# A change to a kernel

A Trainium2 kernel in raw Bass. Each change is traced through the code before it is run; then its result is given, and at the end why.

## The inputs

From the reference program:

~~~python
D_MODEL = 1024
BATCH = 1
SEQ = 256
DEPTH = 1
CHUNK = 64
D_POOL = D_MODEL // 2
POOL_WINDOWS = (2, 4, 8, 16)
POOL_GROUPS = len(POOL_WINDOWS)
POOL_GROUP_DIM = D_POOL // POOL_GROUPS
D_CONV = D_MODEL // 2
CONV_WIDTH = 3
D_IN = D_POOL + 3 * D_CONV + 2 * D_MODEL
N_KEYS = 128
N_EXPERTS = N_KEYS * N_KEYS
PEER_HEADS = 8
PEER_QUERY_DIM = 256
PEER_HALF = PEER_QUERY_DIM // 2
PEER_TOPK = 16
PEER_TOKEN_BLOCK = 128
RMS_EPS = 1e-6
A_HEADS = 8
A_HEAD_DIM = 128
IDX_HEADS = 8
IDX_DIM = 64
TOPK_MAX = 256
Q_BLOCK = 128
REL_BUCKETS = 32
REL_MAX_DIST = 128
B_HEADS = 8
B_HEAD_DIM = D_MODEL // B_HEADS
B_CHUNK = 64
C_HEADS = 4
C_QK_DIM = 256
C_V_DIM = 512
C_CHUNK = 128
N_GROUPS = 4
EXPERTS_PER_GROUP = 8
N_EXPERTS_2 = N_GROUPS * EXPERTS_PER_GROUP
EXPERT_TOPK = 2
D_EXPERT = 512
EPS = 1e-6
A_WIDTH = A_HEADS * A_HEAD_DIM
B_WIDTH = B_HEADS * B_HEAD_DIM
C_QK_WIDTH = C_HEADS * C_QK_DIM
C_V_WIDTH = C_HEADS * C_V_DIM
N_IN = sum(IN_SPLITS)
_drawn_inputs = setup_inputs
def setup_inputs(seed=0):
    out = dict(first_inputs(seed))
    for name, value in second_inputs(seed + 1).items():
        if name != "x":
            out[name + "_2"] = value
    return out
def setup_inputs(seed=0):
    import zlib
    import numpy as np
    out = dict(_drawn_inputs(seed))
    spreads = {}
    factors = {'pool_scale': 2.871,
     'rel_bias_2': 2.79,
     'norm2_g_2': 3.129,
     'hgrn_norm_g_2': 8.0,
     'router_group_b_2': 8.0,
     'router_expert_b_2': 8.0}
    for name, (base, spread) in spreads.items():
        noise = np.random.default_rng([zlib.crc32(name.encode()), seed]).standard_normal(out[name].shape)
        drawn = base * np.exp(spread * noise) if base else spread * noise
        out[name] = jnp.asarray(drawn.astype(out[name].dtype))
    for name, factor in factors.items():
        out[name] = (out[name] * factor).astype(out[name].dtype)
    return out
~~~

## The kernel

This version passes the check below. Parts that the changes do not touch are left out, as marked.

~~~python
from collections import Counter
from contextlib import ExitStack
import numpy as np
import concourse.bass as bass
from concourse import mybir
F32 = mybir.dt.float32
F32R = mybir.dt.float32r
U32 = mybir.dt.uint32
I32 = mybir.dt.int32
ALU = mybir.AluOpType
ACT = mybir.ActivationFunctionType
AX = mybir.AxisListType
# ... lines 13 to 31 left out
        self.sem, self.n, self.seen = sem, 0, Counter()
    def up(self, ins, by=1):
        ins.then_inc(self.sem, by)
        self.n += by
        return ins
    def turn(self, who, times=1):
        self.seen[who] += times
        return self.sem, self.seen[who]
class Chain:
    def __init__(self, e, sem):
        self.e, self.sem, self.n = e, sem, 0
# ... lines 43 to 46 left out
class Chunk:
    def __init__(self, n, src, ring):
        self.n, self.src, self.slot = n, src, n % RING
        self.ap = ring[self.slot][:, :]
        self.parts, self.ada, self.raw = [], None, False
# ... lines 52 to 58 left out
class Weights:
    def __init__(self, ring, sem, tag):
# ... lines 61 to 63 left out
        self.lo = {"V": sem("lo_v" + tag), "G": sem("lo_g" + tag)}
        self.ada = sem("ada" + tag)
        self.chunks, self.ada_steps, self.hi_count, self.lo_count = [], 0, 0, Counter()
        self.through = {}
    def chunk(self, src):
        c = Chunk(len(self.chunks), src, self.ring)
        self.chunks.append(c)
# ... lines 71 to 77 left out
    def ada_pair(self, src):
        pair = [self.chunk(s) for s in halves(src)]
        for c in pair:
            self.ada_steps += 4
            c.ada = self.ada_steps
        return pair
    def split(self, parts, bufs, srcs, engines, cut):
        for src in srcs:
            c = self.chunk(src)
            for q in range(2):
# ... lines 88 to 99 left out
                parts.append(p)
                c.parts.append(p)
class Splitting:
# ... lines 103 to 123 left out
    def take(self, e, who):
        self.taken[who] += 1
        upto = self.taken[who] - 1 + PARTS
        if who == "act":
            self.scalar(e, upto)
        elif who == "pe":
            p = self.parts[self.taken[who] - 1]
            e.wait_ge(self.w.lo[p.eng], p.lo_number + 1)
            return p
        else:
            self.lows(e, who, upto)
class Banks:
    def __init__(self, ps, sem, tag, usable=tuple(range(8))):
# ... lines 137 to 174 left out
def lay_out(ctx, nc, a, out):
# ... lines 176 to 185 left out
    def ar(scope, n, dt=F32):
        m.tags += 1
        return scope.enter_context(nc.sbuf_tensor(f"t{m.tags}", [P, n], dt))[:, :]
    def split_bufs(scope):
        return [(ar(scope, 1024, F32R), ar(scope, 1024, F32R)) for _ in range(PARTS)]
    ring = [sb(f"ring{i}", HALF) for i in range(RING)]
    x_t = sb("x", 2048)
    m.grow = [sb(f"g{i}", 1024)[:, :] for i in range(4)]
# ... lines 194 to 196 left out
    m.mod_d = nc.dram_tensor("mod_scratch", [6, 1024], F32, kind="Internal").ap()
# ... lines 198 to 203 left out
    sig("d_x", "d_small", "d_const", "d_rr", "d_rb", "d_sk", "d_adab", "d_row0", "d_row1", "d_row2", "d_row3",
        "d_mod0", "d_mod1", "d_att", "d_rev", "d_hgrn", "d_ret", "d_moe", "d_out")
# ... lines 206 to 212 left out
    s, scope = Box(), ExitStack()
    m.s1 = s
    s.pgw, s.invc, s.pcs, s.cvw, s.adab = ar(scope, 512), ar(scope, 1024), ar(scope, 4), ar(scope, 12), ar(scope, 512)
    s.cs, s.csg, m.one = m.st[:, 16:24], m.st[:, 24:32], m.st[:, 32:33]
    s.hT = (r3(ar(scope, 2048, F32R), 8), r3(ar(scope, 2048, F32R), 8))
    s.hN_f = ar(scope, 2048)
    s.hN, s.sg = r3(s.hN_f, 2), r3(s.hN_f, 8)
# ... lines 220 to 223 left out
    s.zb, s.zv = (r3(ar(scope, 1024), 4) for _ in range(2))
    s.cy = s.zv
    s.abT = tuple(r3(ar(scope, 1024, F32R), 4) for _ in range(2))
    s.mT = r3(ar(scope, 2048), 8)
    s.tmp = r3(ar(scope, 512), 2)
    s.sp = Splitting(m.w, split_bufs(scope))
    s.msum, s.modr = ([ar(scope, 512) for _ in range(2)] for _ in range(2))
    s.ada = []
    for n in range(6):
        s.sp.expect(pair(a["w_in"], n), "G" if n in (0, 4) else "GV", "cols")
        s.ada.append(m.w.ada_pair(a["ada_w_2"][n]))
    s.sp.expect(pair(a["wbp"], 0), "GV", "wide")
    for n in range(6, 8):
        s.sp.expect(pair(a["w_in"], n), "GV", "cols")
        s.ada.append(m.w.ada_pair(a["ada_w_2"][n]))
    s.sp.expect(pair(a["wbc"], 0), "GV", "wide")
    s.wo = [[m.w.raw(src) for src in halves(a["w_out"][n])] for n in range(2)]
    scope.close()
    s, scope = Box(), ExitStack()
# ... lines 243 to 246 left out
    s.S = ar(scope, 2 * 16 * 128).rearrange("p (t h k) -> p t h k", t=2, h=16)
# ... lines 248 to 256 left out
    s.ab = [ar(scope, 256) for _ in range(2)]
# ... lines 258 to 260 left out
    inner = ExitStack()
    s.hT = (r3(ar(inner, 2048, F32R), 8), r3(ar(inner, 2048, F32R), 8))
    s.rb, s.ohb, s.rrs = ar(inner, 8), ar(inner, 512), ar(inner, 512)
    s.sp = Splitting(m.w, split_bufs(inner))
    s.sk_f = ar(inner, 2048)
# ... lines 266 to 277 stand in the diff
    s.hT = (r3(ar(scope, 2048, F32R), 8), r3(ar(scope, 2048, F32R), 8))
    s.mT = r3(ar(scope, 2048), 8)
    s.sg = r3(m.hold, 8)
    s.rel = ar(scope, 512)
    s.tmp = r3(s.rel, 2)
    s.sp = Splitting(m.w, split_bufs(scope))
    w2, wa, wb, wc = a["w_in_2"], a["w_branch_a_2"], a["w_branch_b_2"], a["w_branch_c_2"]
    def t_(eng, *ns):
        for n in ns:
            s.sp.expect(pair(w2, n), eng, "cols")
# ... lines 288 to 294 stand in the diff
    t_("GV", 15, 16, 17, 18), n_("GV", 19, 23, 20, 24, 21, 25, 22, 26), t_("GV", 31, 32)
    for n in range(4):
        s.sp.expect(pair(wc, n), "GV", "wide")
    s.wo = [m.w.raw(v) for n in range(2) for v in halves(a["w_out_2"][n])]
    at, inner = Box(), ExitStack()
    m.att = at
    at.aq_f, at.ak_f = ar(inner, 2048), ar(inner, 2048)
    at.aq, at.ak = r3(at.aq_f, 8), r3(at.ak_f, 8)
    at.iq = r3(ar(inner, 1024), 4)
    at.ikE, at.ikO = ar(inner, 256), ar(inner, 256)
    at.iw = r3(ar(inner, 16), 2)
    at.bias = [r3(ar(inner, 8 * 128), 8), r3(ar(inner, 8 * 256), 8)]
# ... lines 307 to 318 stand in the diff
    h, inner = Box(), ExitStack()
    m.hg = h
    h.bq, h.bk, h.bb, h.E, h.Gt = (ar(inner, 2048) for _ in range(5))
    h.bl = h.Gt
    h.bi_f, h.bg_f = ar(inner, 2048), ar(inner, 2048)
    h.bi, h.bg = r3(h.bi_f, 2), r3(h.bg_f, 2)
    h.acc = ar(inner, 2048)
    h.accx = h.E[:, 0:1024]
    h.masks = ar(inner, 8 * 128).bitcast(I32)
    h.lbt, h.hg, h.bls, h.sst = ar(inner, 40), ar(inner, 128), ar(inner, 8), ar(inner, 80)
    inner.close()
    sig("h_zero", "lb_diff", "lb_exp", "forget", "h_ln", "level", "level_exp", "factors", "cross_arg",
        "cross_exp", "cross", "f_ready", "h_sig", "h_ms", "h_root", "h_out")
    r, inner = Box(), ExitStack()
    m.rt = r
    r.cq, r.ck = ar(inner, 2048), ar(inner, 2048)
    r.ocT = r3(ar(inner, 16 * 256), 16)
    r.rt1, r.rt2 = ar(inner, 1024), ar(inner, 1024)
    r.at0, r.at1 = r3(ar(inner, 1024), 4), r3(ar(inner, 512), 4)
    r.cv = [r3(ar(inner, 1024), 2) for _ in range(2)]
    r.cg = [r3(ar(inner, 1024), 2) for _ in range(2)]
    r.oc = [r3(r.rt1, 2), r3(r.rt2, 2)]
    r.tab, r.cst = ar(inner, 1536), ar(inner, 40)
    r.sjunk = s.rel
    inner.close()
    scope.close()
    sig("rotated", "r_sum", "r_ms", "r_root", "cg_sig", "oc_hi", "oc_lo", "residual", "h3")
    o, scope = Box(), ExitStack()
    m.s4 = o
    o.hT_f = ar(scope, 2048)
    o.hT, o.junk = r3(o.hT_f, 8), o.hT_f[:, 0:1024]
    o.hNh, o.hNl = (r3(ar(scope, 2048, F32R), 2) for _ in range(2))
# ... lines 351 to 358 left out
    o.sgb = [ar(scope, 512) for _ in range(2)]
    o.hge = [ar(scope, 512) for _ in range(2)]
    o.hgT = [(r3(ar(scope, 512, F32R), 4), r3(ar(scope, 512, F32R), 4)) for _ in range(2)]
    bufs = split_bufs(scope)
    o.yg = [ar(scope, 1024) for _ in range(2)]
    o.ytmp = ar(scope, 512)
    sig("hn_hi", "hn_lo", "groups", "gate_max", "gate_exp", "gate_gap", "gate_exp2", "counted", "gates_done")
    def routed(w):
        sp = Splitting(w, bufs)
        for src, ex in ([("eg", 0), ("eu", 0)] + [(src, ex + (src != "ed")) for ex in range(32)
                                                  for src in ("eg", "eu", "ed") if ex + (src != "ed") < 32]):
            sp.expect(halves(a[src][ex]), "V" if sp.parts or w is not m.w else "G", "rows")
# ... lines 371 to 373 left out
        p.first, p.w, p.b, p.sp, p.who = first, w, b, sp, who
# ... lines 375 to 393 left out
def pe_cols(m, e, sp, key, xs):
    xh, xl = xs
    for half in range(2):
        ps = m.b.claim(e, sub(key, half))
        for j in range(2):
            p = sp.take(e, "pe")
            o = ps[:, j * 256:j * 256 + 256]
            for k in range(8):
                e.matmul(o, p.lo[:, k, :], xh[:, k, :], start=k == 0, stop=False)
            for k in range(8):
                e.matmul(o, p.hi[:, k, :], xl[:, k, :], start=False, stop=False)
            for k in range(8):
                ins = e.matmul(o, p.hi[:, k, :], xh[:, k, :], start=False, stop=k == 7)
            sp.through[p.n] = m.b.told(ins, sub(key, half))
            yield
def pe_rows(m, e, sp, key, xs):
    xh, xl = xs
    ps = [m.b.claim(e, sub(key, tt)) for tt in range(2)]
    for q in range(4):
        p = sp.take(e, "pe")
        for tt in range(2):
            rows = slice(tt * 128, tt * 128 + 128)
            for kk in range(2):
                k, w = 2 * q + kk, slice(kk * 512, kk * 512 + 512)
                e.matmul(ps[tt], xh[:, k, rows], p.hi[:, w], start=k == 0, stop=False)
                e.matmul(ps[tt], xl[:, k, rows], p.hi[:, w], start=False, stop=False)
                ins = e.matmul(ps[tt], xh[:, k, rows], p.lo[:, w], start=False, stop=k == 7)
            if tt or q == 3:
                sp.through[p.n] = m.b.told(ins, sub(key, tt))
        yield
def pe_block_pair(m, e, p, outs, xs, first, last):
    xh, xl = xs
    for j in range(2):
        cs = slice(j * 128, j * 128 + 128)
        for i, (w, y) in enumerate(((p.lo, xh), (p.hi, xl), (p.hi, xh))):
# ... lines 429 to 442 left out
def pe_ada(m, e, s, first, last, loads):
    def summed(n):
        ps = m.b.claim(e, ("mod", n))
        e.wait_ge(m.w.ada, s.ada[n - first][1].ada)
        e.matmul(ps[0:1, :], m.one, s.msum[n % 2], start=True, stop=False)
        e.wait_ge(*loads)
        m.b.told(e.matmul(ps[0:1, :], m.ident[0:12, n:n + 1], s.adab[0:12, :], start=False, stop=True), ("mod", n))
    for n in range(first, last):
        for k in range(8):
            if n > first and k == 3:
                summed(n - 1)
            yield
    yield
    yield
    summed(last - 1)
    yield
def pour(steps, n=2):
    for _ in range(n):
        next(steps, None)
def pe_mixers1(m, e):
    s, b = m.s1, m.b
    e.wait_ge(m.ones.sem, 1)
    ada = pe_ada(m, e, s, 0, 8, (m.d_small.sem, 32))
# ... lines 466 to 469 left out
    for key in "pcbv":
        for _ in pe_cols(m, e, s.sp, key, s.hT):
            pour(ada)
    for br in range(2):
        part = 0
        for n in range(2):
            for _ in pe_cols(m, e, s.sp, ("gate1", br, n), s.hT):
                pour(ada)
# ... lines 478 to 492 left out
        for q in range(4):
            ps, p = b.claim(e, ("br", br, q)), s.sp.take(e, "pe")
            ins = pe_block_pair(m, e, p, [ps[:, 0:256], ps[:, 256:512]], s.abT, True, True)
            s.sp.through[p.n] = b.told(ins, ("br", br, q))
            if br:
                pour(ada, 1)
    e.wait_ge(*m.merged.turn("pe"))
    for tt in range(2):
        pe_raw_out(m, e, "wo1", s.mT, s.wo, tt)
    pour(ada, 100)
def pe_retrieval(m, e):
# ... lines 504 to 510 left out
        for tt in range(2):
# ... lines 512 to 518 left out
    for n in range(4):
        for part, _ in enumerate(pe_cols(m, e, s.sp, ("q", n), s.hT)):
            if n and part == 0:
                scores(n - 1)
    scores(3)
# ... lines 524 to 537 stand in the diff
            v = s.gb[col % NGB]
            e.matmul(sums[tt][0], s.diag[col % 4], v[:, 1024:1536], start=first, stop=last)
            ins = e.matmul(sums[tt][1], s.diag[col % 4], v[:, 1536:2048], start=first, stop=last)
            b.told(ins, ("pick", col))
# ... lines 542 to 545 left out
def pe_merge(m, e, key, chunks, oT):
    for u, c in enumerate(chunks):
# ... lines 548 to 554 left out
def run(steps):
    for _ in steps:
        pass
def pe_attention(m, e):
# ... lines 559 to 562 left out
    run(pe_cols(m, e, s.sp, ("iq", 0), s.hT))
    run(pe_cols(m, e, s.sp, ("aq", 0), s.hT))
    e.wait_ge(*m.small_lo.turn("pe"))
    wh, wl = r3(t.wsh, 8), r3(t.wsl, 8)
    for key, rows, cols in (("ik", 128, slice(0, 128)), ("iwT", 8, slice(128, 136))):
        o = b.claim(e, key)[0:rows, 0:256]
        for k in range(8):
            e.matmul(o, wh[:, k, cols], s.hT[0][:, k, :], start=k == 0, stop=False)
            e.matmul(o, wh[:, k, cols], s.hT[1][:, k, :], start=False, stop=False)
            ins = e.matmul(o, wl[:, k, cols], s.hT[0][:, k, :], start=False, stop=k == 7)
# ... lines 573 to 580 left out
    for tt in range(2):
# ... lines 582 to 589 left out
    run(pe_cols(m, e, s.sp, ("aq", 1), s.hT))
    e.wait_ge(m.d_rev.sem, 256)
    for tt in range(2):
# ... lines 593 to 597 left out
    for n in range(2):
        run(pe_cols(m, e, s.sp, ("ak", n), s.hT))
    e.wait_ge(*b.taken(("aq", 1, 1)))
    e.wait_ge(*b.taken(("ak", 1, 1)))
    for tt in range(2):
        n = 128 * (tt + 1)
        qs = slice(tt * 128, tt * 128 + 128)
        for hp in range(4):
            ps = b.claim(e, ("logit", tt, hp))
            for j in range(2):
# ... lines 608 to 617 stand in the diff
        e.wait_ge(*m.att_p.turn("pe"))
        for k in range(tt + 1):
            for hq in range(2):
# ... lines 621 to 624 left out
        for hq in range(2):
# ... lines 626 to 628 left out
            for j in range(4):
                h = 4 * hq + j
                for k in range(tt + 1):
                    ins = e.matmul(ps[:, j * 128:j * 128 + 128], t.av[:, k, h * 128:h * 128 + 128],
# ... lines 633 to 637 left out
def pe_recurrence(m, e):
    s, h, b = m.s3, m.hg, m.b
    b3 = lambda ap: r3(ap, 8)
    for key in (("bf", 0), ("bf", 1), ("bq", 0), ("bq", 1)):
        run(pe_cols(m, e, s.sp, key, s.hT))
    def filling():
        for key in ("bi", "bg"):
            for n in range(2):
                yield from pe_rows(m, e, s.sp, (key, n), s.hT)
        for n in range(2):
            yield from pe_cols(m, e, s.sp, ("gate2", "b", n), s.hT)
# ... lines 649 to 662 left out
    for lv in range(7):
        for hf in range(2):
            e.wait_ge(*m.factors.turn("pe"))
            products(lv, hf, h.Gt, h.Gt)
            pour(filler, 1)
    pour(filler, 2)
# ... lines 669 to 678 left out
    for tt in range(2):
# ... lines 680 to 690 left out
    run(filler)
# ... lines 692 to 696 left out
def pe_retention(m, e):
    s, r, b = m.s3, m.rt, m.b
    for key in (("cq", 0), ("cq", 1), ("ck", 0), ("ck", 1)):
        run(pe_cols(m, e, s.sp, key, s.hT))
    def values(h):
        run(pe_rows(m, e, s.sp, ("cv", h), s.hT))
        run(pe_rows(m, e, s.sp, ("cg", h), s.hT))
# ... lines 704 to 723 left out
        for tt in range(2):
# ... lines 725 to 734 left out
    for n in range(2):
        run(pe_cols(m, e, s.sp, ("gate2", "c", n), s.hT))
    turn_back(3)
    ps = []
    for kq in range(4):
        i = kq % 2
        e.wait_ge(*m.oc_lo.turn("pe"))
        for q in range(4):
            p = s.sp.take(e, "pe")
            if kq == 0:
                ps += [b.claim(e, ("mc", 2 * q + j)) for j in range(2)]
            ins = pe_block_pair(m, e, p, [x[:, 0:256] for x in ps[2 * q:2 * q + 2]],
                                [x[:, 4 * i:4 * i + 4, :] for x in s.hT], kq == 0, kq == 3)
# ... lines 748 to 752 left out
    for tt in range(2):
        pe_raw_out(m, e, "wo3", s.mT, [s.wo[0:2], s.wo[2:4]], tt)
def pe_routing(m, e):
# ... lines 756 to 763 left out
    for tt in range(2):
        for k in range(8):
            ins = e.matmul(ps[:, tt * 36:tt * 36 + 36], o.hT[:, k, tt * 128:tt * 128 + 128], rw3[:, k, :],
# ... lines 767 to 778 left out
def pe_experts(m, e, p):
    o, b, sp = m.s4, p.b, p.sp
# ... lines 781 to 783 left out
    for k in range(8):
        for part, src in enumerate((o.hNh, o.hNl)):
# ... lines 786 to 805 left out
    def up(ex, between):
        rows = slice(ex // 8 * 128, ex // 8 * 128 + 128)
        for part in range(2):
            if part:
                between()
            ps = b.claim(e, ("up", ex, part))
            for q in range(4):
                w = sp.take(e, "pe")
                for kk in range(2):
                    k, cs = 2 * q + kk, slice(kk * 512, kk * 512 + 512)
                    e.matmul(ps, o.xg[0][:, k, rows], w.hi[:, cs], start=k == 0, stop=False)
                    e.matmul(ps, o.xg[1][:, k, rows], w.hi[:, cs], start=False, stop=False)
                    ins = e.matmul(ps, o.xg[0][:, k, rows], w.lo[:, cs], start=False, stop=k == 7)
                sp.through[w.n] = b.told(ins, ("up", ex, part))
# ... lines 820 to 825 left out
    def down(ex):
# ... lines 827 to 838 left out
        for k in range(4):
            w = sp.take(e, "pe")
# ... lines 841 to 850 left out
        for tt in range(2):
# ... lines 852 to 889 left out
    for tt in tiles:
# ... lines 891 to 900 left out
def act_cols(m, e, sp, key, dst, n, fn=ACT.Copy, off=None, free=()):
    for half in range(2):
        for j in range(2):
            sp.take(e, "act")
            if j:
                if half == 0 and free:
                    e.wait_ge(*free)
                d = dst[:, 4 * n + 2 * half:4 * n + 2 * half + 2, :]
                act_out(m, e, sub(key, half), d if off is None else d[:, :, off:off + 256], fn)
            yield
def act_rows(m, e, sp, key, dst, n, free=()):
    for q in range(4):
        sp.take(e, "act")
        if q == 3:
            if free:
                e.wait_ge(*free)
            for tt in range(2):
                e.wait_ge(*m.b.full(sub(key, tt)))
                m.b.emptied(e.activation(dst[:, tt, n * 512:n * 512 + 512], m.b.ap(sub(key, tt)), ACT.Copy), sub(key, tt))
        yield
def act_ada(m, e, s, first, last):
    def stored(n):
        i = n % 2
        d = (m.d_mod0, m.d_mod1)[i]
        e.wait_ge(*m.b.full(("mod", n)))
        e.wait_ge(d.sem, d.n)
        m.b.emptied(e.activation(s.modr[i][0:1, :], m.b.ap(("mod", n))[0:1, :], ACT.Copy), ("mod", n))
        e.wait_ge(*m.b.taken(("mod", n)))
        d.up(e.dma_start(m.mod_d[n // 2:n // 2 + 1, n % 2 * 512:n % 2 * 512 + 512], s.modr[i][0:1, :]), 16)
    for n in range(first, last):
        for k in range(8):
            if n > first and k == 6:
                stored(n - 1)
            yield
    yield
    yield
    yield
    stored(last - 1)
def act_row(m, e, d, i, src):
    d.up(e.dma_start(m.grow[i], src.partition_broadcast(P)), 16)
# ... lines 941 to 944 left out
def act_mixers1(m, e):
# ... lines 946 to 948 left out
    act_row(m, e, m.d_x, 0, a["g_mix"][0, :])
    m.d_small.up(e.dma_start(s.cs, a["c_2"]), 16)
    m.d_small.up(e.dma_start(s.adab[0:12, :], a["ada_b_2"].rearrange("o (n c) -> (o n) c", n=12)), 16)
# ... lines 952 to 954 left out
    act_turn_split(m, e, "hT1", s.hT[0], 8)
    for dst, src in ((s.pgw, a["pgw"]), (s.invc, a["cst"][:, C_INV:C_INV + 1024]), (s.pcs, a["pcs"]), (s.cvw, a["cvw"])):
        m.d_const.up(e.dma_start(dst, src), 16)
    act_row(m, e, m.d_const, 1, a["g_ffn"][0, :])
    act_row(m, e, m.d_const, 2, a["g_final"])
    e.wait_ge(m.d_small.sem, 32)
    m.silu_c.up(e.activation(s.csg, s.cs, ACT.Sigmoid))
    ada = act_ada(m, e, s, 0, 8)
    for key, dst, off in (("p", s.pp[0], 16), ("c", s.cu, 2), ("b", s.zb, 0), ("v", s.zv, 0)):
        for _ in act_cols(m, e, s.sp, key, dst, 0, off=off):
            pour(ada)
    for br in range(2):
# ... lines 967 to 971 left out
        for n in range(2):
            free = b.taken(("br", 0, 3)) if br and n == 0 else ()
            for _ in act_cols(m, e, s.sp, ("gate1", br, n), s.sg, n, ACT.Sigmoid, free=free):
                pour(ada)
# ... lines 976 to 984 left out
        for q in range(4):
            s.sp.take(e, "act")
            if br:
                pour(ada, 1)
    for tt in range(2):
        e.wait_ge(*b.taken(("wo1", tt, 1)))
        act_norm(m, e, m.x, s.pf_f, (tt,))
    pour(ada, 100)
def act_retrieval(m, e):
# ... lines 994 to 997 left out
    act_turn_split(m, e, "hT2", s.hT[0], 8)
    def scores(q):
        for tt in range(2):
# ... lines 1001 to 1005 left out
    for n in range(4):
        for part, _ in enumerate(act_cols(m, e, s.sp, ("q", n), s.qT, n)):
# ... lines 1008 to 1012 left out
    e.wait_ge(*b.taken("rr"))
    m.d_rr.up(e.dma_start(m.rr_d, s.rrs[0:8, :]), 16)
    expo(0, 0)
# ... lines 1016 to 1023 stand in the diff
    act_row(m, e, m.d_row1, 1, m.mod_d[1, :])
    act_row(m, e, m.d_row3, 3, m.mod_d[0, :])
    def gelu(c0):
        e.wait_ge(*m.dotted.turn("act"))
        m.gelu.up(e.activation(s.act[:, c0:c0 + 2], s.act[:, c0:c0 + 2], ACT.Gelu))
# ... lines 1029 to 1033 left out
        m.fin_sq.up(e.activation(s.junk, rows, ACT.Square, accum_out=ss[:, 1:2]))
# ... lines 1035 to 1037 left out
    for c0 in range(0, 256, 2):
        for begin, end, tt, q in PICK_PLAN:
            if begin <= c0 < end:
# ... lines 1041 to 1048 stand in the diff
        for col in range(c0, c0 + 2):
            if col >= 4:
                e.wait_ge(*b.full(("pick", col - 4)))
            m.diag.up(e.activation(s.diag[col % 4], m.ident, ACT.Copy, scale=s.wts[:, col:col + 1]))
        if c0 in (134, 254):
            finish(c0 // 200)
# ... lines 1055 to 1060 stand in the diff
    for tt in range(2):
        n = 128 * (tt + 1)
        for h in range(8):
            m.d_rev.up(e.dma_start(t.bias[tt][:, h, :], bass.AP(
# ... lines 1065 to 1067 left out
    run(act_cols(m, e, s.sp, ("aq", 0), t.aq, 0))
# ... lines 1069 to 1074 left out
    for tt in range(2):
        n = 128 * (tt + 1)
        for hp in range(4):
# ... lines 1078 to 1104 stand in the diff
        act_out(m, e, ("pv", tt, 1), r3(t.ak_f, 8)[:, 4:8, tt * 128:tt * 128 + 128], n=4)
def act_recurrence(m, e):
    s, h, b, a = m.s3, m.hg, m.b, m.a_in
    b3 = lambda ap: r3(ap, 8)
    m.d_hgrn.up(e.dma_start(h.masks, a["masks"]), 16)
    m.d_hgrn.up(e.dma_start(h.lbt[:, 0:8], a["hgrn_lb_raw_2"]), 16)
    m.d_hgrn.up(e.dma_start(h.hg, a["hgrn_norm_g_2"][0, :].partition_broadcast(P)), 16)
    run(act_cols(m, e, s.sp, ("bf", 0), b3(h.bk), 0, ACT.Sigmoid))
# ... lines 1113 to 1118 stand in the diff
    run(act_cols(m, e, s.sp, ("bq", 1), b3(h.bq), 1))
    def filling():
        for key, dst in (("bi", h.bi), ("bg", h.bg)):
            for n in range(2):
                yield from act_rows(m, e, s.sp, (key, n), dst, n)
        for n in range(2):
            free = b.taken(("ma", 3)) if n == 0 else ()
            yield from act_cols(m, e, s.sp, ("gate2", "b", n), s.sg, n, ACT.Sigmoid, free=free)
# ... lines 1127 to 1133 left out
    for lv in range(7):
        for hf in range(2):
            if lv < 6:
                decays(hf)
            pour(filler, 1)
    pour(filler, 2)
# ... lines 1140 to 1145 stand in the diff
    for tt in range(2):
        e.wait_ge(*b.full(("ho", tt, 1)))
        b.emptied(e.activation(oN[:, tt, 512:1024], b.ap(("ho", tt, 1)), ACT.Copy), ("ho", tt, 1))
    run(filler)
# ... lines 1150 to 1154 left out
def act_retention(m, e):
    s, r, b, a = m.s3, m.rt, m.b, m.a_in
    m.d_ret.up(e.dma_start(r.tab, a["cst"][:, C_COS:C_COS + 1536]), 16)
    for key, dst in (("cq", r.cq), ("ck", r.ck)):
        for n in range(2):
            run(act_cols(m, e, s.sp, (key, n), r3(dst, 8), n))
    def values(h):
        i = h % 2
        run(act_rows(m, e, s.sp, ("cv", h), r.cv[i], 0, free=b.full(("ro", h - 2, 1)) if h >= 2 else ()))
        for q in range(4):
            s.sp.take(e, "act")
        if h >= 2:
            e.wait_ge(*b.taken(("ro", h - 2, 1)))
        for tt in range(2):
            e.wait_ge(*b.full(("cg", h, tt)))
            m.cg_sig.up(e.activation(r.cg[i][:, tt, :], b.ap(("cg", h, tt)), ACT.Sigmoid))
# ... lines 1171 to 1178 left out
        for tt in range(2):
# ... lines 1180 to 1186 left out
    for n in range(2):
        free = m.merged.turn("act", 2) if n == 0 else ()
        run(act_cols(m, e, s.sp, ("gate2", "c", n), s.sg, n, ACT.Sigmoid, free=free))
    turn_back(3)
    def parted(kq):
# ... lines 1192 to 1194 left out
        e.wait_ge(*b.full(("gate2", "c", 1, 1) if kq < 2 else ("mc4", kq - 2, 3)))
        m.oc_hi.up(e.activation(s.hT[0][:, 4 * i:4 * i + 4, :], r.ocT[:, 4 * kq:4 * kq + 4, :], ACT.Copy))
    parted(0)
    parted(1)
    for kq in range(4):
        for q in range(4):
            s.sp.take(e, "act")
        if kq < 2:
            parted(kq + 2)
    for tt in range(2):
# ... lines 1205 to 1207 left out
    act_row(m, e, m.d_row0, 0, m.mod_d[5, :])
def act_routing(m, e):
# ... lines 1210 to 1213 left out
    for kp in (1, 3):
        act_out(m, e, ("hT4", kp), o.hT[:, 2 * kp:2 * kp + 2, :])
    m.hn_hi.up(e.activation(o.hNh, r3(m.hold, 2), ACT.Copy))
    m.run1.sp.scalar(e, PARTS)
def act_experts(m, e, p):
    o, b, sp = m.s4, p.b, p.sp
# ... lines 1220 to 1234 left out
    def up(ex):
        for part in range(2):
            if part:
                e.wait_ge(*b.full(("up", ex, 0)))
                if ex >= 2:
                    e.wait_ge(*b.taken(("up", ex - 2, 1)))
                b.emptied(e.activation(o.sgb[ex % 2], b.ap(("up", ex, 0)), ACT.Silu), ("up", ex, 0))
                if ex:
                    turned(ex - 1)
            for q in range(4):
                sp.take(e, "act")
    up(0)
    for ex in range(32):
# ... lines 1248 to 1251 left out
        for k in range(4):
            sp.take(e, "act")
# ... lines 1254 to 1282 left out
    for tt in range(2):
# ... lines 1284 to 1300 left out
    for tt in tiles:
# ... lines 1302 to 1312 left out
def dve_ada(m, e, s, first, last):
    for n in range(first, last):
        i = n % 2
        for k in range(8):
            c = s.ada[n - first][k // 4]
            w = r3(c.ap, 4)[:, k % 4, :]
            if k % 4 == 0:
                e.wait_ge(*m.w.ready(c))
            if k == 0:
                if n - 2 >= first:
                    e.wait_ge(*m.b.full(("mod", n - 2)))
                ins = e.tensor_scalar(s.msum[i], w, m.s1.csg[:, 0:1], None, ALU.mult)
            else:
                e.wait_ge(m.w.ada, c.ada - 4 + k % 4)
                ins = e.scalar_tensor_tensor(out=s.msum[i], in0=w, scalar=m.s1.csg[:, k:k + 1], in1=s.msum[i],
                                             op0=ALU.mult, op1=ALU.add)
            ins.then_inc(m.w.ada, 1)
            yield
    yield
    yield
    yield
# ... lines 1334 to 1346 left out
def dve_mixers1(m, e):
    s, b = m.s1, m.b
    dve_norm(m, e, m.x, m.grow[0], s.hN)
    dve_turn_split(m, e, "hT1", *s.hT, 8)
    e.wait_ge(*m.silu_c.turn("dve"))
    m.v(e.tensor_tensor(s.csg, s.csg, s.cs, ALU.mult))
    ada = dve_ada(m, e, s, 0, 8)
    for _ in range(16):
        s.sp.take(e, "V")
        pour(ada)
# ... lines 1357 to 1376 left out
    for br in range(2):
# ... lines 1378 to 1380 left out
        for part in range(8):
            s.sp.take(e, "V")
            pour(ada)
# ... lines 1384 to 1393 left out
        for q in range(4):
            s.sp.take(e, "V")
            e.wait_ge(*b.taken(("gate1", br, q // 2, q % 2)))
            dve_gated(m, e, ("br", br, q), s.mT, 2 * q, s.sg[:, 2 * q:2 * q + 2, :], s.tmp, br == 0, q == 3)
            if br:
                pour(ada, 1)
    for tt in range(2):
# ... lines 1401 to 1404 left out
        dve_norm(m, e, m.x, m.grow[1], r3(m.hold, 2), (tt,))
    pour(ada, 100)
# ... lines 1407 to 1484 left out
def dve_retrieval(m, e):
    s, b = m.s2, m.b
    dve_turn_split(m, e, "hT2", *s.hT, 8)
    now = iter(())
    for n in range(4):
        for part in range(4):
            if part == 0 and n in (1, 2):
                now = dve_picks(m, e, 0, n - 1)
# ... lines 1493 to 1500 stand in the diff
    def dots(c0):
        for col in range(c0, c0 + 2):
            g = s.gb[col % NGB]
# ... lines 1504 to 1507 left out
    def finish(tt):
# ... lines 1509 to 1515 left out
        m.fin_a.up(e.tensor_tensor(rows, xs, m.grow[2], ALU.mult))
# ... lines 1517 to 1525 left out
        m.v(e.scalar_tensor_tensor(out=rows, in0=rows, scalar=rr[:, 1:2], in1=m.grow[1], op0=ALU.mult, op1=ALU.mult))
        e.wait_ge(m.d_row3.sem, 16)
        m.finished.up(e.tensor_tensor(rows, rows, m.grow[3], ALU.add))
        m.v(e.scalar_tensor_tensor(out=xs, in0=xs, scalar=r[:, 0:1], in1=m.grow[2], op0=ALU.mult, op1=ALU.mult))
    dots(0)
    steps = {}
    for c0 in range(0, 256, 2):
        for begin, end, tt, q in PICK_PLAN:
            if begin <= c0 < end:
# ... lines 1535 to 1542 stand in the diff
        m.weighted.up(e.tensor_tensor(s.wts[:, c0:c0 + 2], s.wts[:, c0:c0 + 2], s.act[:, c0:c0 + 2], ALU.mult))
        if c0 in (134, 254):
            finish(c0 // 200)
def takes(e, sp, n):
    for _ in range(n):
        sp.take(e, "V")
def dve_attention(m, e):
    s, t, b = m.s3, m.att, m.b
    dve_turn_split(m, e, "hT3", *s.hT, 8)
    takes(e, s.sp, 4)
    e.wait_ge(*m.small_hi.turn("dve"))
    m.small_lo.up(e.tensor_tensor(t.wsl, t.wsm, t.wsh.bitcast(F32), ALU.subtract))
    takes(e, s.sp, 4)
# ... lines 1556 to 1558 left out
    for tt in range(2):
# ... lines 1560 to 1572 left out
        m.v(e.max(t.m8, sc))
        m.v(e.match_replace(sc2, t.m8, sc, -BIG))
        for _ in range(7):
# ... lines 1576 to 1587 stand in the diff
        L3 = r3(t.Ls[tt], 8)
        for hp in range(4):
            key = ("logit", tt, hp)
# ... lines 1591 to 1595 left out
            e.wait_ge(*b.taken(("logit", tt, hp)))
        mx = t.mx[:, 24 * tt:24 * tt + 8]
        m.v(e.scalar_tensor_tensor(out=L3, in0=free_dims(t.sc2[tt], [0, 8], [1, n]), scalar=-1e30, in1=L3,
# ... lines 1599 to 1613 stand in the diff
        dve_out(m, e, ("pv", tt, 0), r3(t.ak_f, 8)[:, 0:4, tt * 128:tt * 128 + 128], 4)
    for u in range(4):
        e.wait_ge(*b.taken(("gate2", "a", u // 2, u % 2)))
        dve_gated(m, e, ("ma", u), s.mT, 2 * u, s.sg[:, 2 * u:2 * u + 2, :], s.tmp, True)
def dve_recurrence(m, e):
# ... lines 1619 to 1621 left out
    takes(e, s.sp, 4)
# ... lines 1623 to 1629 left out
    takes(e, s.sp, 4)
# ... lines 1631 to 1638 left out
    takes(e, s.sp, 4)
# ... lines 1640 to 1642 left out
    takes(e, s.sp, 4)
# ... lines 1644 to 1679 left out
    for lv in range(7):
        for hf in range(2):
            scaled(lv, hf)
            if lv < 6:
                e.wait_ge(m.factors.sem, m.factors.n)
                decays(lv + 1, hf)
            kept(lv - 1 if lv else 7, done[lv + 1], done[lv], hf)
# ... lines 1687 to 1692 stand in the diff
    v8 = lambda ap: free_dims(ap, [256, 8], [0, 64])
    m.v(e.tensor_tensor(h.bls[:, 0:8], free_dims(lastc(0), [256, 8]), free_dims(lastc(1), [256, 8]), ALU.add))
    e.tensor_tensor(E4[:, :, 0, :], free_dims(h.bls[:, 0:8], [1, 8], [0, 64]), B4[:, :, 0, :], ALU.subtract)
# ... lines 1696 to 1698 left out
    takes(e, s.sp, 2)
# ... lines 1700 to 1708 left out
    for tt in range(2):
        e.wait_ge(*b.full(("ho", tt, 0)))
        b.emptied(e.tensor_copy(oN[:, tt, 0:512], b.ap(("ho", tt, 0))), ("ho", tt, 0))
    for tt in range(2):
# ... lines 1713 to 1718 left out
    takes(e, s.sp, 8)
# ... lines 1720 to 1725 left out
    for u in range(4):
        e.wait_ge(*b.taken(("gate2", "b", u // 2, u % 2)))
        dve_gated(m, e, ("mb", u), s.mT, 2 * u, s.sg[:, 2 * u:2 * u + 2, :], s.tmp, False, u == 3)
def dve_retention(m, e):
# ... lines 1730 to 1735 left out
    for key, src in (("cq", r.cq), ("ck", r.ck)):
        takes(e, s.sp, 8)
# ... lines 1738 to 1748 left out
    def values(h):
        i = h % 2
        takes(e, s.sp, 8)
        for tt in range(2):
# ... lines 1753 to 1763 left out
    for h in range(4):
# ... lines 1765 to 1769 left out
        ms, sq, r_, t_ = (r.cst[:, 8 * q:8 * q + 2] for q in range(1, 5))
# ... lines 1771 to 1773 left out
        dve_inv_sqrt(m, e, r_, sq, ms, t_)
        if h >= 2:
            e.wait_ge(*b.full(("oc", h - 2, 1)))
        for tt in range(2):
# ... lines 1778 to 1781 left out
    takes(e, s.sp, 8)
    turn_back(3)
    def parted(kq):
        i = kq % 2
        hi, lo = (t[:, 4 * i:4 * i + 4, :] for t in s.hT)
# ... lines 1787 to 1791 left out
    for kq in range(4):
        for q in range(4):
            s.sp.take(e, "V")
            for j in range(2 if kq == 3 else 0):
                key, d, g = ("mc", 2 * q + j), s.mT[:, 2 * q + j, :], s.sg[:, 2 * q + j, :]
                e.wait_ge(*b.full(key))
                e.wait_ge(*b.taken(("gate2", "c", q // 2, q % 2)))
# ... lines 1799 to 1808 left out
    for tt in range(2):
        for n in range(2):
            key, xs = ("wo3", tt, n), m.x[:, tt, n * 512:n * 512 + 512]
            e.wait_ge(*b.full(key))
            b.emptied(e.tensor_tensor(s.rel, b.ap(key), m.grow[0][:, n * 512:n * 512 + 512], ALU.mult), key)
# ... lines 1814 to 1819 left out
        dve_norm(m, e, m.x, m.grow[1], hN, (tt,))
        e.wait_ge(m.normed.sem, m.normed.n)
        m.h3.up(e.tensor_tensor(hN[:, tt, :], hN[:, tt, :], m.grow[2], ALU.add))
# ... lines 1823 to 1836 left out
def dve_routing(m, e):
    o, b = m.s4, m.b
    for kp in (0, 2):
        dve_out(m, e, ("hT4", kp), o.hT[:, 2 * kp:2 * kp + 2, :])
# ... lines 1841 to 1845 left out
    run(dve_first_one(m, e, free_dims(sc4[:, 16:17], [4, 2], [1, 4]), lg3[:, :, 0:4], 0, 4, 24))
# ... lines 1847 to 1902 left out
def dve_experts(m, e, p):
    o, b, sp = m.s4, p.b, p.sp
    for g in range(4):
        for tt in range(2):
# ... lines 1907 to 1910 left out
    for k in range(8):
        e.wait_ge(*b.full(("xg", k, 1)))
        b.emptied(e.tensor_copy(o.xg[1][:, k, :], b.ap(("xg", k, 1))), ("xg", k, 1))
        pour(steps, 7)
    run(steps)
# ... lines 1916 to 1925 left out
        b.emptied(e.tensor_tensor(hl, r3(b.ap(("turn", ex)), 4), hh.bitcast(F32), ALU.subtract), ("turn", ex))
    def up(ex):
        for part in range(2):
            if part:
                if ex:
                    turned(ex - 1)
                else:
                    places()
            takes(e, sp, 4)
        e.wait_ge(*b.taken(("up", ex, 0)))
        e.wait_ge(*b.full(("up", ex, 1)))
        if ex >= 2:
            e.wait_ge(*b.full(("turn", ex - 2)))
        b.emptied(e.scalar_tensor_tensor(out=o.hge[ex % 2], in0=o.sgb[ex % 2], scalar=o.gsel[:, ex:ex + 1],
                                         in1=b.ap(("up", ex, 1)), op0=ALU.mult, op1=ALU.mult), ("up", ex, 1))
    def back(g):
        for tt in range(2):
            for n in range(2):
                key, xs = ("back", g, tt, n), m.x[:, tt, n * 512:n * 512 + 512]
                e.wait_ge(*b.full(key))
                b.emptied(e.tensor_tensor(o.ytmp, b.ap(key), m.grow[0][:, n * 512:n * 512 + 512], ALU.mult), key)
# ... lines 1947 to 1950 left out
    for ex in range(32):
# ... lines 1952 to 1955 left out
        takes(e, sp, 4)
# ... lines 1957 to 1960 left out
def vector_program(m, e):
# ... lines 1962 to 1982 left out
    e.wait_ge(m.d_row3.sem, 48)
    for tt in range(2):
        dve_norm(m, e, m.x, m.grow[3], r3(m.hold, 2), (tt,))
def pool_program(m, e):
# ... lines 1987 to 1990 left out
    s.sp.lows(e, "G", len(s.sp.parts))
    barrier(m, e, 1, ("mod", 7))
    s = m.s2
    s.sp.lows(e, "G", len(s.sp.parts))
# ... lines 1995 to 2009 left out
    s.sp.lows(e, "G", 11)
    for tt in range(2):
        e.wait_ge(*m.scored.turn("pool"))
        m.causal.up(e.affine_select(out=t.sc[tt], in_=t.sc[tt], pattern=[[-1, 128 * (tt + 1)]], compare_op=ALU.is_ge,
                                    fill=-BIG, base=tt * 128, channel_multiplier=1))
    s.sp.lows(e, "G", 39)
    barrier(m, e, 3, ("ma", 3))
    s.sp.lows(e, "G", 43)
# ... lines 2018 to 2021 left out
    s.sp.lows(e, "G", 79)
# ... lines 2023 to 2029 left out
def load(e, w, b):
    for c in w.chunks:
        if c.n >= RING:
# ... lines 2033 to 2035 left out
            if old.ada is not None:
                e.wait_ge(w.ada, old.ada)
# ... lines 2038 to 2048 left out
def build(nc, a, out):
    with ExitStack() as ctx:
# ... lines 2051 to 2053 left out
        def _(e):
            tensor_program(m, e)
        @block.scalar
        def _(e):
            scalar_program(m, e)
        @block.vector
        def _(e):
            vector_program(m, e)
        @block.gpsimd
        def _(e):
            pool_program(m, e)
        @block.sync
        def _(e):
# ... lines 2067 to 2099 left out
def kernel(**inputs):
# ... lines 2101 to 2111 left out
    aq, ak, av, iq, ik, iw, bq, bf, bi, bg, cq, ck, cv, cg, ga, gb, gc = (
# ... lines 2113 to 2154 left out
~~~

## The check

Each version is built for the chip and then run in the instruction-level simulator with its race detector on. The run must end, and the outputs must be finite and agree with the reference within bounds. A version can fail by a data race, a semaphore race, a deadlock, NaN or inf, wrong values, a read of memory that it has not written, or a refusal by the build. The simulator fills memory that was never written with NaN and refuses most reads of bytes that still belong to an earlier tile.

## Change 1, to the kernel above

~~~diff
--- before.py
+++ after.py
@@ -266,12 +266,9 @@
     s.sk = r3(s.sk_f, 16)
     for n in range(4):
         s.sp.expect(pair(a["w_q"], n), "G", "cols")
-    s.ada = [m.w.ada_pair(a["ada_w_2"][n]) for n in range(8, 12)]
     inner.close()
     s.gb = [s.qT_f[:, 0:2048], s.qT_f[:, 2048:4096]] + [ar(scope, 2048) for _ in range(NGB - 2)]
     s.diag = [ar(scope, 128) for _ in range(4)]
-    s.adab = ar(scope, 512)
-    s.msum, s.modr = ([ar(scope, 512) for _ in range(2)] for _ in range(2))
     scope.close()
     s, scope = Box(), ExitStack()
     m.s3 = s
@@ -288,7 +285,11 @@
     def n_(eng, *ns):
         for n in ns:
             s.sp.expect(pair(w2, n), eng, "rows")
-    t_("V", 4), t_("G", 0, 1, 2, 3), n_("G", 5, 6), t_("G", 27), t_("GV", 28)
+    t_("V", 4), t_("G", 0, 1, 2, 3)
+    s.ada = []
+    for n, unit in enumerate((lambda: n_("G", 5), lambda: n_("G", 6), lambda: t_("G", 27), lambda: t_("GV", 28))):
+        unit()
+        s.ada.append(m.w.ada_pair(a["ada_w_2"][8 + n]))
     s.wa = [m.w.raw(wa[n]) for n in range(4)]
     t_("GV", 9, 10, 7, 8), n_("GV", 11, 12), n_("G", 13, 14), t_("G", 29, 30)
     s.wb = [m.w.raw(wb[n]) for n in range(4)]
@@ -307,12 +308,15 @@
     at.Ls = [ar(inner, 8 * 128), ar(inner, 8 * 256)]
     at.sc, at.sc2 = ([ar(inner, 128), ar(inner, 256)] for _ in range(2))
     at.m8, at.mx = ar(inner, 8), ar(inner, 48)
+    s.adab = ar(inner, 512)
+    s.msum = [ar(inner, 512) for _ in range(2)]
     first = ExitStack()
     at.wsm = ar(first, 8 * 136)
     at.wsh, at.wsl = ar(first, 8 * 136, F32R), ar(first, 8 * 136, F32R)
     at.flip = ar(first, 128)
     first.close()
     at.av = r3(ar(inner, 2048), 2)
+    s.modr = [ar(inner, 512) for _ in range(2)]
     inner.close()
     at.PT = [[r3(at.aq_f[:, 0:1024], 8), None], [r3(at.aq_f[:, 1024:2048], 8), r3(at.Ls[0], 8)]]
     sig("keys_zero", "small_hi", "small_lo", "scored", "causal", "logits", "att_exp", "att_p", "rows_ready")
@@ -524,14 +528,11 @@
     ps = b.claim(e, "rr")
     e.wait_ge(m.d_rb.sem, 32)
     b.told(e.matmul(ps[0:8, :], s.rb[0:32, :], s.ohb[0:32, :], start=True, stop=True), "rr")
-    ada = pe_ada(m, e, s, 8, 12, (m.d_adab.sem, 16))
     sums = [[b.claim(e, ("sum", tt, n)) for n in range(2)] for tt in range(2)]
     pinned = {b.at["sum", tt, n][0] for tt in range(2) for n in range(2)}
     b.usable = [i for i in range(8) if i not in pinned]
     b.next = 4 * ((b.next + 3) // 4)
     for c0 in range(0, 256, 2):
-        if 200 <= c0 < 236:
-            pour(ada)
         for col in range(c0, c0 + 2):
             tt, first, last = col // 128, col % 128 == 0, col % 128 == 127
             e.wait_ge(*m.diag.turn("pe"))
@@ -608,10 +609,14 @@
                 h = 2 * hp + j
                 ins = e.matmul(ps[:, j * 256:j * 256 + n], t.aq[:, h, qs], t.ak[:, h, 0:n], start=True, stop=True)
             b.told(ins, ("logit", tt, hp))
+    ada = pe_ada(m, e, s, 8, 12, (m.d_adab.sem, 16))
     for n in range(2):
-        run(pe_rows(m, e, s.sp, ("av", n), s.hT))
+        for _ in pe_rows(m, e, s.sp, ("av", n), s.hT):
+            pour(ada)
     for n in range(2):
-        run(pe_cols(m, e, s.sp, ("gate2", "a", n), s.hT))
+        for _ in pe_cols(m, e, s.sp, ("gate2", "a", n), s.hT):
+            pour(ada)
+    pour(ada, 100)
     e.wait_ge(*b.taken(("av", 1, 1)))
     for tt in range(2):
         L3 = r3(t.Ls[tt], 8)
@@ -1016,8 +1021,6 @@
     expo(0, 1)
     e.wait_ge(*b.full(("score", 3, 1)))
     e.wait_ge(m.d_rr.sem, 16)
-    m.d_adab.up(e.dma_start(s.adab[0:12, :], a["ada_b_2"].rearrange("o (n c) -> (o n) c", n=12)), 16)
-    ada = act_ada(m, e, s, 8, 12)
     act_row(m, e, m.d_row0, 0, a["norm1_g_2"][0, :])
     e.wait_ge(m.d_mod0.sem, 64)
     e.wait_ge(m.d_mod1.sem, 64)
@@ -1041,8 +1044,6 @@
                 at, each = share(PICK_STEPS, (end - begin) // 2, (c0 - begin) // 2)
                 if at <= EXPO_STEP < at + each:
                     expo(tt, q)
-        if 200 <= c0 < 236:
-            pour(ada)
         if c0 + 2 < 256:
             gelu(c0 + 2)
         e.wait_ge(*m.weighted.turn("act"))
@@ -1055,6 +1056,7 @@
 def act_attention(m, e):
     s, t, b, a = m.s3, m.att, m.b, m.a_in
     m.d_att.up(e.dma_start(t.wsm, a["w_small"]), 16)
+    m.d_adab.up(e.dma_start(s.adab[0:12, :], a["ada_b_2"].rearrange("o (n c) -> (o n) c", n=12)), 16)
     m.d_att.up(e.dma_start(t.flip, a["cst"][:, C_OH + 512:C_OH + 640]), 16)
     act_turn_split(m, e, "hT3", s.hT[0], 8)
     run(act_cols(m, e, s.sp, ("iq", 0), t.iq, 0))
@@ -1078,27 +1080,26 @@
             key = ("rel", tt, hp)
             e.wait_ge(*b.full(key))
             b.emptied(e.activation(r3(t.Ls[tt], 8)[:, 2 * hp:2 * hp + 2, :], r3(b.ap(key), 2)[:, :, 0:n], ACT.Relu), key)
-    e.wait_ge(m.d_mod0.sem, 96)
-    e.wait_ge(m.d_mod1.sem, 96)
     act_row(m, e, m.d_row0, 0, m.mod_d[2, :])
-    act_row(m, e, m.d_row1, 1, m.mod_d[4, :])
     act_row(m, e, m.d_row2, 2, m.mod_d[3, :])
     act_row(m, e, m.d_row3, 3, a["norm2_g_2"][0, :])
     run(act_cols(m, e, s.sp, ("aq", 1), t.aq, 1))
-    e.wait_ge(*m.rows_ready.turn("act"))
-    act_row(m, e, m.d_row3, 3, a["final_norm_g_2"])
     for tt in range(2):
         hs = 4 >> tt
         for hq in range(8 // hs):
             act_out(m, e, ("flip", tt, hq), t.bias[tt][:, hq * hs:hq * hs + hs, :], n=hs)
     for n in range(2):
         run(act_cols(m, e, s.sp, ("ak", n), t.ak, n))
-    for tt in range(2):
-        run(act_rows(m, e, s.sp, ("av", tt), t.av, tt))
+    ada = act_ada(m, e, s, 8, 12)
+    for tt in range(2):
+        for _ in act_rows(m, e, s.sp, ("av", tt), t.av, tt):
+            pour(ada)
         e.wait_ge(*m.logits.turn("act"))
         m.att_exp.up(e.activation(t.Ls[tt], t.Ls[tt], ACT.Exp))
     for n in range(2):
-        run(act_cols(m, e, s.sp, ("gate2", "a", n), s.sg, n, ACT.Sigmoid))
+        for _ in act_cols(m, e, s.sp, ("gate2", "a", n), s.sg, n, ACT.Sigmoid):
+            pour(ada)
+    pour(ada, 100)
     for tt in range(2):
         for k in range(tt + 1):
             act_out(m, e, ("pT", tt, k, 1), t.PT[tt][k][:, 4:8, :], n=4)
@@ -1113,6 +1114,9 @@
     e.wait_ge(*m.lb_diff.turn("act"))
     m.lb_exp.up(e.activation(h.lbt[:, 16:24], h.lbt[:, 8:16], ACT.Exp))
     run(act_cols(m, e, s.sp, ("bf", 1), b3(h.bk), 1, ACT.Sigmoid))
+    e.wait_ge(m.d_mod0.sem, 96)
+    e.wait_ge(m.d_mod1.sem, 96)
+    act_row(m, e, m.d_row1, 1, m.mod_d[4, :])
     run(act_cols(m, e, s.sp, ("bq", 0), b3(h.bq), 0))
     e.wait_ge(*m.f_ready.turn("act"))
     m.h_ln.up(e.activation(h.bl, h.bl, ACT.Ln))
@@ -1140,6 +1144,8 @@
     e.wait_ge(*m.cross_arg.turn("act"))
     m.cross_exp.up(e.activation(h.E, h.E, ACT.Exp))
     act_out(m, e, ("cross", 1), b3(h.accx)[:, 4:8, :], n=4)
+    e.wait_ge(*m.rows_ready.turn("act"))
+    act_row(m, e, m.d_row3, 3, a["final_norm_g_2"])
     e.wait_ge(*b.taken(("bg", 1, 1)))
     m.h_sig.up(e.activation(h.Gt, h.bg_f, ACT.Sigmoid))
     oN = r3(h.bq, 2)
@@ -1493,8 +1499,6 @@
             pour(now, 16)
     run(dve_softmax(m, e, 0, 0))
     run(dve_softmax(m, e, 0, 1))
-    e.wait_ge(m.d_adab.sem, 16)
-    ada = dve_ada(m, e, s, 8, 12)
     e.wait_ge(m.d_row0.sem, 16)
     e.wait_ge(m.d_row1.sem, 16)
     m.v(e.scalar_tensor_tensor(out=m.grow[1], in0=m.grow[1], scalar=1.0, in1=m.grow[0], op0=ALU.add, op1=ALU.mult))
@@ -1535,8 +1539,6 @@
                 if begin == c0:
                     steps[tt, q] = dve_chosen(m, e, tt, q)
                 pour(steps[tt, q], share(PICK_STEPS, (end - begin) // 2, (c0 - begin) // 2)[1])
-        if 200 <= c0 < 236:
-            pour(ada)
         if c0 + 2 < 256:
             dots(c0 + 2)
         e.wait_ge(*m.gelu.turn("dve"))
@@ -1576,12 +1578,7 @@
             m.v(e.max(t.m8, sc2))
             m.v(e.match_replace(sc2, t.m8, sc2, -BIG))
         m.v(e.tensor_tensor(sc2, sc2, sc, ALU.is_equal))
-    takes(e, s.sp, 4)
-    e.wait_ge(m.d_row1.sem, 32)
-    e.wait_ge(m.d_row3.sem, 32)
-    m.rows_ready.up(e.scalar_tensor_tensor(out=m.grow[1], in0=m.grow[1], scalar=1.0, in1=m.grow[3],
-                                           op0=ALU.add, op1=ALU.mult))
-    takes(e, s.sp, 8)
+    takes(e, s.sp, 12)
     e.wait_ge(*b.taken(("flip", 1, 3)))
     for tt in range(2):
         n = 128 * (tt + 1)
@@ -1599,15 +1596,21 @@
                                    op0=ALU.mult, op1=ALU.add))
         m.v(e.tensor_reduce(mx, L3, AX.X, ALU.max))
         m.logits.up(e.tensor_tensor(L3, L3, free_dims(mx, [1, 8], [0, n]), ALU.subtract))
-    for tt in range(2):
-        takes(e, s.sp, 4)
+    ada = dve_ada(m, e, s, 8, 12)
+    for tt in range(2):
+        for _ in range(4):
+            s.sp.take(e, "V")
+            pour(ada)
         n = 128 * (tt + 1)
         L3, o = r3(t.Ls[tt], 8), 24 * tt
         e.wait_ge(*m.att_exp.turn("dve"))
         m.v(e.tensor_reduce(t.mx[:, o + 8:o + 16], L3, AX.X, ALU.add))
         m.v(e.reciprocal(t.mx[:, o + 16:o + 24], t.mx[:, o + 8:o + 16]))
         m.att_p.up(e.tensor_tensor(L3, L3, free_dims(t.mx[:, o + 16:o + 24], [1, 8], [0, n]), ALU.mult))
-    takes(e, s.sp, 8)
+    for _ in range(8):
+        s.sp.take(e, "V")
+        pour(ada)
+    pour(ada, 100)
     for tt in range(2):
         for k in range(tt + 1):
             dve_out(m, e, ("pT", tt, k, 0), t.PT[tt][k][:, 0:4, :], 4)
@@ -1687,6 +1690,10 @@
             takes(e, s.sp, 1)
     for hf in range(2):
         kept(6, 6, 5, hf)
+    e.wait_ge(m.d_row1.sem, 32)
+    e.wait_ge(m.d_row3.sem, 32)
+    m.rows_ready.up(e.scalar_tensor_tensor(out=m.grow[1], in0=m.grow[1], scalar=1.0, in1=m.grow[3],
+                                           op0=ALU.add, op1=ALU.mult))
     B4 = h.bb.rearrange("p (h c t) -> p h c t", h=8, c=4)
     E4 = h.E.rearrange("p (h c t) -> p h c t", h=8, c=4)
     lastc = lambda c: h.bb[:, c * 64 + 63:c * 64 + 64]
~~~

### Trace

1. Diff, in order.
- Layout, retrieval: the ada pairs 8 to 11, `s.adab`, `s.msum` and `s.modr` leave.
- Layout, stage 3: the four pairs sit behind w_in_2 tiles 5, 6, 27, 28 in the ring.
- Layout, attention: `s.adab` and `s.msum` go before `first`, `s.modr` after `at.av`.
- PE: `pe_ada` moves from the pick loop to the av and gate2-a loops (banks ("mod", 8..11)).
- ACT: `act_ada` and the adab DMA move to attention. The waits for d_mod0/d_mod1 ≥ 96 and the row 1 load move into `act_recurrence` after ("bf", 1). The rows_ready wait and final-norm row move behind ("cross", 1).
- DVE: `dve_ada` moves likewise, its `d_adab` wait goes, and the rows_ready product moves to the recurrence.

2. Step counts. The generators' loops over n and k have 4 × 8 = 32 yields. The loops have 8 av and 8 gate trips, each pouring 2, hence 32 steps, and `pour(ada, 100)` finishes the tail on all three engines. First trip: DVE does n=8, k=0,1. Middle: after trip 8 it has 16 steps, so n=8 and 9 are summed. Last: n=11, k=6,7. PE and ACT keep the same pace.

3. Row semaphores. d_mod0 stands at 64 after n=0,2,4,6; `stored(8)` waits for 64, n=10 makes 96, and d_mod1 goes the same way with n=9, 11. Row 1 reads `mod_d[4]`, which is n=8,9, behind both 96 waits. Rows 0 and 2 read mod_d[2] and [3], n=4..7, covered by the earlier waits for 64. d_row3 goes 16, 32, then 48 only after rows_ready, so DVE's wait for 32 has one meaning. This closes.

4. Could rows_ready deadlock? ACT issues row 1 before ("bq", 0), long before DVE leaves the level loop. DVE posts rows_ready before it builds the cross arguments, and ACT waits for it after `cross_arg`. There is no cycle.

5. Who writes adab before its readers? `m.d_adab.up(e.dma_start(s.adab[0:12, :]...` runs at the start of attention, and PE's `e.wait_ge(*loads)` with (d_adab, 16) precedes the matmul. DVE never reads adab, so its removed wait covered nothing that it still needs. `s.msum` is written at k=0 before it is accumulated.

6. Ring order. Stage 3 becomes av0, ada8, av1, ada9, g27, ada10, g28, ada11, wa (4 raw), tile 9. Does a take need a chunk behind an ada pair that DVE has not consumed? Pool's targets 39 = 36+3 and 79 = 76+3 point to a lookahead of three parts. RING and the assignment of "GV" parts are in left-out lines. With six slots, tile 9's first chunk reuses ada11's first, free after DVE step 28, which follows its take of part 34. ACT's take 34 asks for part 37 and waits on that. DVE's take 34 would ask for part 37 only if it were a V part; with G first it is not. Take 35 asks for part 38, in a chunk by then loadable. Part 39 needs step 32, and ACT and Pool wait for it, but with G first DVE does not. With G first and six slots there is no cycle; a smaller ring would be a hazard that the printed lines cannot settle.

7. Addresses of the new buffers, in floats from the base of `inner`: aq, ak to 4096; iq 5120; ikE/ikO 5632; iw 5648; bias 8720; Ls 11792; sc, sc2 12560; m8, mx 12616; adab 13128; msum 14152. `first` holds wsm 14152–15240, wsh –16328, wsl –17416, flip –17544. After it closes, av is 14152–16200 and modr is 16200–16712 and 16712–17224.

8. modr over wsh and wsl: PE reads those for ik and iwT early in attention. ACT's first write to modr waits for full ("mod", 8), posted by a later matmul. The Trainium skill's TensorE page says that MATMULs start and complete in program order, so that wait covers the reads. It closes, and flip (from 17416) is not touched.

9. What comes next over modr? `h` opens at the same base: bq, bk, bb, E, Gt to 10240; bi 12288; bg 14336; acc 16384; masks 16384–17408. So modr[0] overlaps the tail of acc and the start of masks, and modr[1] lies wholly in masks, on partition 0.

10. Is the last read of modr finished by then? `stored(10)` and `stored(11)` issue `d.up(e.dma_start(m.mod_d[...], s.modr[i][0:1, :]), 16)`. Each `e.wait_ge(d.sem, d.n)` covers the store two earlier only, so n=10 and n=11 stay unwaited. After `pour(ada, 100)` come the pT and pv copies. Then `act_recurrence` opens with `m.d_hgrn.up(e.dma_start(h.masks, a["masks"]), 16)`. The waits for 96 now stand after ("bf", 1), behind that write. Formerly they stood in attention, so every stage-2 store was known complete before the masks load.

11. Does sharing ACT's queue order the two DMAs? The Trainium skill's DMA page says that DMAs through the same engine are not ordered and that only the completion semaphore shows a transfer done. At whole-DMA level nothing at all orders those on different SDMA engines, and a one-row store and a 128-partition load spread differently.

12. Does the stage barrier order them? `barrier(m, e, 3, ("ma", 3))` names a PSUM key, as `barrier(m, e, 1, ("mod", 7))` does, and a taken bank shows a compute copy done, not a store. Its body is left out. DVE's writes to acc overlap modr[0] too, but they come after ACT's `h_ln`, which stands behind both waits for 96.

13. Other new accesses: msum and adab lie under bg, whose writes come after PE's ("mod", 11) was copied out by ACT itself. Operand widths and engines are those already used, and stage 3's attention peak of 17544 stays below the recurrence's 17664, so space is not at issue.

14. Weighing: the store of modr (n=10, 11) against the masks load is an unordered read and write of the same bytes on every schedule, unless the unseen barrier waits for the d_mod semaphores. The ring cycle is only possible. The forecast is a data race, at the masks load of the recurrence.

Verdict before the run: it fails with a data race (chance of passing: 32 in 100).

### Result

The version failed with a data race.

~~~text
RaceCondition: Single-core race (core 0)
WRITE(t122) without proper synchronization with prior op READ(t113) that updates s_d_mod0 to 96, but this WRITE only waited on s_d_mod0 >= 80. The prior op is SDMA packets on HWDGE queue of Activation (qActDynamicHW) engines 0 (#50 on engine 0).
Prior Instruction I-13991 : ACT DMACopy wait:S[s_out4]>=15 out=[dt.float32@mod_scratch_set+5120:[[512, 1], [1, 512]]] in=[dt.float32@t113_set:[[512, 1], [1, 512]]] queue=qActDynamicHW mode=Copy oob_is_err=True cce_op=AluOpType.bypass single_packet=False ant_dge_precooked=True  update:S[s_d_mod0]+=16
Current Instruction I-23207 :  PL Memset out=[dt.float32@t122_set:[[2048, 128], [1, 2048]]] mode=Const constant=0  update:S[s_h_zero]++1
~~~

## Trying a fix

Step 10 found the unwaited stores: I-13991 is n=10, row 5 of `mod_d`, reading t113, `s.modr[0]`. By allocation order t122 is `h.acc`, whose Pool memset knew only `stored(10)`'s 80. Both 96 waits must precede ACT's "pT" copies, ordering `h.masks`, Pool and DVE.

~~~diff
--- before.py
+++ after.py
@@ -1101,4 +1101,6 @@
             pour(ada)
     pour(ada, 100)
+    e.wait_ge(m.d_mod0.sem, 96)
+    e.wait_ge(m.d_mod1.sem, 96)
     for tt in range(2):
         for k in range(tt + 1):
@@ -1115,6 +1117,4 @@
     m.lb_exp.up(e.activation(h.lbt[:, 16:24], h.lbt[:, 8:16], ACT.Exp))
     run(act_cols(m, e, s.sp, ("bf", 1), b3(h.bk), 1, ACT.Sigmoid))
-    e.wait_ge(m.d_mod0.sem, 96)
-    e.wait_ge(m.d_mod1.sem, 96)
     act_row(m, e, m.d_row1, 1, m.mod_d[4, :])
     run(act_cols(m, e, s.sp, ("bq", 0), b3(h.bq), 0))
~~~

All four stores have been issued once `pour(ada, 100)` ends, so the waits can be met. ACT's later "pT" and "pv" copies feed the matmuls before ("ma", 3), so the barrier likely carries 96 to Pool's memset; the masks load follows on ACT itself. Row 1 stays behind both waits, and space is unchanged. What remains is a second fault in the moved `rows_ready` rows or later stages, which seems less likely than a pass. Chance of passing: 85 in 100.

The patched version passed the check.

The run confirms that the moved waits close the race; the patched version was not run on a chip. The patch cures the fault, and the ada steps stay in attention's av and gate loops. "Both 96 waits must precede ACT's "pT" copies" is too strict: waits before the last "pv" copy, which also feeds ("ma", 3), would likely reach Pool by the same chain. Only the `d_mod0` wait answers the message, since `modr[1]`, whose last store `d_mod1` counts, does not touch `acc`. The try guessed at the left-out barrier. No run tested either hunk alone.

## Why change 1 failed

The deciding rule comes from the message and the DMA page: only the full completion count shows that a DMA is done, so a compute engine needs that count, or another order after the store's read, before it rewrites the store's source bytes. In the passing kernel `modr` lay in the retrieval scope, and ACT waited for both full counts mid-attention, ahead of the recurrence. A chip could be harmed: the store may carry zeros in its first 184 columns into `mod_scratch` (not run).

The trace in hindsight. Steps 9 and 10 decided it: the overlap of `modr[0]` with `acc`, and the last stores left unwaited. Recounting gives the trace's addresses again.

Step 14 is false in its pair: "at the masks load of the recurrence". The reported write is Pool's memset. Step 12 came near with "DVE's writes to acc", but the reported writer is Pool. No message shows a race at the masks load. The message puts the n=10 store on engine 0 of ACT's queue, and by the DMA page's split partition 0 of a 128-partition load is on engine 0 too. Within one ring a later packet's write comes after an earlier packet's read, so the masks load is likely ordered after the store's read. Step 14's "unordered read and write of the same bytes on every schedule" is therefore not borne out for that load, and step 11 is too broad, because it leaves out this order.

Step 12 rested on the left-out barrier; the message settles that Pool knew only 80. Step 6 rested on a guessed "six slots" and left-out part assignment; the patched version keeps that ring order and passes, so its doubt is settled for the simulator.

To carry over. When the source bytes of a DMA are reused later, check that the full count of the last store from them, or another order after its read, precedes each writer's first write over them, since a wait for the store two earlier leaves the last ones open.
